# A change to a kernel

A Trainium2 kernel in Tile. Each change is traced through the code before it is run; then its result is given, and at the end why.

## The inputs

From the reference program:

~~~python
D_MODEL = 1024
BATCH = 1
SEQ = 1024
DEPTH = 1
DEC_BATCH = 1
DEC_SEQ = 32
PAST_LEN = 1024
CHUNK = 64
D_ATT = D_MODEL // 2
D_SSM = D_MODEL // 2
D_MIX = D_ATT + D_SSM
N_HEADS = D_ATT // 64
HEAD_DIM = 64
SSM_GROUP = 16
N_SSM_GROUPS = D_SSM // SSM_GROUP
STATE_DIM = 64
Q_BLOCK = 128
EPS = 1e-6
D_IN = 4 * D_ATT + 2 * D_SSM
kernel_name = 'hymba_s5_stickbreaking_stream_step'
~~~

The reference program's inputs, by name, type and shape:

~~~text
x_prompt: float32 [1, 1024, 1024]
x_sample: float32 [1, 32, 1024]
cache_k: float32 [1, 1, 1024, 8, 64]
cache_v: float32 [1, 1, 1024, 8, 64]
state_ssm_re: float32 [1, 1, 32, 64]
state_ssm_im: float32 [1, 1, 32, 64]
ln_g: float32 [1, 1024]
w_in: float32 [1, 1024, 3072]
ssm_a_re: float32 [1, 32, 64]
ssm_a_im: float32 [1, 32, 64]
ssm_log_dt: float32 [1, 32]
ssm_b_re: float32 [1, 32, 64, 16]
ssm_b_im: float32 [1, 32, 64, 16]
ssm_c_re: float32 [1, 32, 16, 64]
ssm_c_im: float32 [1, 32, 16, 64]
ssm_d: float32 [1, 512]
w_glu: float32 [1, 512, 512]
b_glu: float32 [1, 512]
g_att: float32 [1, 512]
g_ssm: float32 [1, 512]
w_out: float32 [1, 1024, 1024]
final_g: float32 [1024]
~~~

## The kernel

This version passes the check below. Parts that the changes do not touch are left out, as marked.

~~~python
import math
from contextlib import ExitStack
import concourse.bass as bass
import concourse.tile as tile
from concourse import mybir
from concourse._compat import with_exitstack
F32 = mybir.dt.float32
F32R = mybir.dt.float32r
BF = mybir.dt.bfloat16
I32 = mybir.dt.int32
AF = mybir.ActivationFunctionType
OP = mybir.AluOpType
D = 1024
TP = 1024
TS = 32
T = TP + TS
H = 8
KT = D // 128
EPS = 1e-6
TC = [(0, 256), (256, 384), (640, 416)]
NM = 416
NCH = 133
NB = 134
# ... lines 24 to 30 stand in the diff
               y_out, kT_out, vT_out, st_out):
    nc = tc.nc
    const = ctx.enter_context(tc.tile_pool(name="const", bufs=1))
    big = ctx.enter_context(tc.tile_pool(name="big", bufs=1))
    wst = ctx.enter_context(tc.tile_pool(name="wst", bufs=2))
    dram = ctx.enter_context(tc.tile_pool(name="dram", bufs=1, space=bass.MemoryType.DRAM))
    psum = ctx.enter_context(tc.tile_pool(name="psum", bufs=1, space=bass.MemoryType.PSUM))
    ctx.enter_context(tc.manual_schedule())
    def pt(tag, n):
        return psum.tile([128, 512], F32, name=tag, tag=tag, bufs=n)
    def p_pj():
        return pt("pj", 2)
    def p_z():
        return pt("z", 3)
    def p_tr():
        return pt("tr", 2)
    def p_pv():
        return pt("pv", 1)
    def act(out, in_, f=AF.Copy, **kw):
        nc.scalar.activation(out, in_, f, **kw)
    def tt(out, a, b, op, eng=None):
        (eng or nc.vector).tensor_tensor(out, a, b, op)
    def ts(out, a, s1, s2, o1, o2=None, eng=None):
        if o2 is None:
            (eng or nc.vector).tensor_scalar(out, a, s1, None, o1)
        else:
            (eng or nc.vector).tensor_scalar(out, a, s1, s2, o1, o2)
    lng = const.tile([128, KT], F32, name="lng")
    nc.sync.dma_start(lng, ln_g)
    xh = big.tile([128, KT, T], F32R, name="xh")
    xl = big.tile([128, KT, T], F32R, name="xl")
# ... lines 62 to 76 stand in the diff
    ident = const.tile([128, 128], F32, name="ident")
    identb = const.tile([128, 128], BF, name="identb")
    maskb = const.tile([128, 160], BF, name="maskb")
    ones = const.tile([128, 128], F32, name="ones")
    nc.vector.memset(ones, 1.0)
    gatt = const.tile([128, 4], F32, name="gatt")
    gssm = const.tile([128, 4], F32, name="gssm")
    bglu = const.tile([128, 4], F32, name="bglu")
    rsA = const.tile([128, 9], F32, name="rsA")
    rsS = const.tile([128, 9], F32, name="rsS")
    Q = {}
    def open_pair0():
        p0 = ctx.enter_context(tc.tile_pool(name="p0", bufs=1))
        Q["A"] = p0.tile([128, TP], F32R, name="qA")
        Q["K"] = p0.tile([128, TP], F32R, name="kA")
        qB[0] = p0.tile([128, TP], F32R, name="qB0")
        kB[0] = p0.tile([128, TP], F32R, name="kB0")
        kL[0] = p0.tile([128, TP], F32R, name="kL0")
        vS[0] = p0.tile([128, 8, 256], F32R, name="vS0")
        for nm in ("BDh", "BDl"):
            Q[nm] = p0.tile([128, 4, 128], F32R, name=nm)
            nc.gpsimd.memset(Q[nm].bitcast(F32), 0.0)
        Q["KSh"] = p0.tile([128, 4, TS], F32R, name="KSh")
        Q["KSl"] = p0.tile([128, 4, TS], F32R, name="KSl")
        Q["VS"] = p0.tile([TS, 4, 256], F32R, name="VS")
        Q["sqA"] = p0.tile([128, T], F32, name="sqA")
    qB, kB, kL, vS = {}, {}, {}, {}
    kvst = ctx.enter_context(tc.tile_pool(name="kvst", bufs=2))
    ssm_d = [dram.tile([128, T], F32, name=f"ssm_d{m}") for m in range(4)]
    att_d = [dram.tile([128, T], F32, name=f"att_d{m}") for m in range(4)]
    def rsqrt(out, src, inv_n, t1, t2):
        ts(t1, src, inv_n, EPS, OP.mult, OP.add)
# ... lines 109 to 112 left out
        ts(t2, t2, -0.5, 1.5, OP.mult, OP.add)
# ... lines 114 to 116 left out
    xin = tc.tile_pool(name="xin", bufs=1, side="right")
    xp = xin.__enter__()
    xr = {}
    def x_load(i):
        t0, n = TC[i]
        xr[i] = xp.tile([128, KT, n], F32, name=f"xr{i}")
        for k in range(0, KT, 4):
            nc.sync.dma_start(xr[i][:, k:k + 4], xTr[:, k:k + 4, t0:t0 + n])
    def x_split(i):
        t0, n = TC[i]
        for k in range(KT):
            c = xh[:, k, t0:t0 + n]
            act(c, xr[i][:, k, :n], scale=lng[:, k:k + 1])
            nc.vector.scalar_tensor_tensor(xl[:, k, t0:t0 + n], xr[i][:, k, :n], lng[:, k:k + 1], c,
                                           OP.mult, OP.subtract)
    def x_sq(i):
        sq = xr[i]
        act(sq, sq, AF.Square)
        tt(sq[:, 0:4], sq[:, 0:4], sq[:, 4:8], OP.add, nc.gpsimd)
        tt(sq[:, 0:2], sq[:, 0:2], sq[:, 2:4], OP.add)
        tt(sq[:, 0], sq[:, 0], sq[:, 1], OP.add)
    def x_rs(i):
        t0, n = TC[i]
        sq = xr[i]
        ps = p_z()
        nc.tensor.matmul(ps[:, :n], ones, sq[:, 0], start=True, stop=True)
        t1 = kvst.tile([128, NM], F32, name="kv_out")
        t2 = kvst.tile([128, NM], F32, name="kv_out")
        rsqrt(rsx[:, t0:t0 + n], ps[:, :n], 1.0 / D, t1[:, :n], t2[:, :n])
    x_load(0)
    w_load(0)
    x_load(1)
    x_load(2)
    nc.sync.dma_start(ident, consts_in[:, 0:128])
    cst = xp.tile([128, 160], F32, name="cst")
    nc.sync.dma_start(cst, consts_in[:, 128:288])
    nc.sync.dma_start(gatt, g_att)
    nc.sync.dma_start(gssm, g_ssm)
    nc.sync.dma_start(bglu, b_glu)
# ... lines 156 to 161 stand in the diff
            f[0] -= 1
        while later and later[0][0] <= 0:
            later.pop(0)[1]()
    def proj(ci, evac):
        wh, wl = hi_t.pop(ci), lo_t.pop(ci)
        for i, (t0, n) in enumerate(TC):
            ps = p_pj()
            for k in range(KT):
# ... lines 170 to 179 stand in the diff
        yield 0.0
        while later:
            yield 0.0
            run_later()
    def scaled(i, t0, n, ps, st):
        o = st.tile([128, NM], F32, name="kv_out")
        tt(o[:, :n], ps[:, :n], rsx[:, t0:t0 + n], OP.mult)
        return o
    def split_q(p, st):
        def evac(i, t0, n, ps):
            m = min(n, TP - t0)
            c = slice(t0, t0 + m)
            qo = scaled(i, t0, n, ps, st)
            qa, qb = Q["A"], qB[p % 2]
            act(qa[0:64, c], qo[0:64, :m])
            act(qb[64:128, c], qo[64:128, :m])
            tt(qa[64:128, c], qo[0:64, :m], qa[0:64, c], OP.subtract)
            tt(qb[0:64, c], qo[64:128, :m], qb[64:128, c], OP.subtract)
            if m < n:
                for hh in range(2):
                    r = slice(64 * hh, 64 * hh + 64)
                    s = 32 * (2 * (p % 2) + hh)
                    act(Q["BDh"][r, p, s:s + 32], qo[r, m:n])
                    tt(Q["BDl"][r, p, s:s + 32], qo[r, m:n], Q["BDh"][r, p, s:s + 32], OP.subtract)
        return evac
    def split_k(p, st):
        def evac(i, t0, n, ps):
            m = min(n, TP - t0)
            c = slice(t0, t0 + m)
            ko = scaled(i, t0, n, ps, st)
            nc.sync.dma_start(kT_out[p * 128:(p + 1) * 128, t0:t0 + n], ko[:, :n])
            ka, kb, kl = Q["K"], kB[p % 2], kL[p % 2]
            act(ka[0:64, c], ko[0:64, :m])
            act(kb[64:128, c], ko[64:128, :m])
            tt(kl[0:64, c], ko[0:64, :m], ka[0:64, c], OP.subtract)
            tt(kl[64:128, c], ko[64:128, :m], kb[64:128, c], OP.subtract)
            act(ka[64:128, c], ko[0:64, :m])
            act(kb[0:64, c], ko[64:128, :m])
            if m < n:
                act(Q["KSh"][:, p], ko[:, m:n])
                tt(Q["KSl"][:, p], ko[:, m:n], Q["KSh"][:, p], OP.subtract)
        return evac
    def split_v(p, st):
        def evac(i, t0, n, ps):
            vo = scaled(i, t0, n, ps, st)
            nc.sync.dma_start(vT_out[p * 128:(p + 1) * 128, t0:t0 + n], vo[:, :n])
            def fin():
                m = min(n, TP - t0)
                nb = m // 128
                pp = p_tr()
                for b in range(nb):
                    nc.tensor.transpose(pp[:, b * 128:(b + 1) * 128], vo[:, b * 128:(b + 1) * 128], ident)
                if m < n:
                    nc.tensor.transpose(pp[0:TS, nb * 128:(nb + 1) * 128], vo[:, m:n], ident)
                b0 = t0 // 128
# ... lines 235 to 241 stand in the diff
            act(dst[:, :, 192 * hh:192 * hh + 64], src[:, :, 64 * hh:64 * hh + 64])
        for hh in range(2):
            tt(dst[:, :, 64 + 64 * hh:128 + 64 * hh], src[:, :, 64 * hh:64 * hh + 64],
               dst[:, :, 192 * hh:192 * hh + 64], OP.subtract)
    def drain(g):
        for _ in g:
# ... lines 248 to 259 stand in the diff
            nc.vector.tensor_copy(identb, ident)
            nc.vector.tensor_copy(maskb, cst)
            xin.__exit__(None, None, None)
            y1 = s1.enter_context(tc.tile_pool(name="y1", bufs=1, side="right"))
            Y1["y"] = y1.tile([128, 4, T], F32, name="y_nat")
            Y1["sq"] = y1.tile([128, T], F32, name="sqS")
            Y1["g"] = y1.tile([128, 4, T], F32, name="tgs")
        s2 = s1.enter_context(ExitStack())
        ss = s2.enter_context(tc.tile_pool(name="ss", bufs=1))
        pin = ss.tile([128, 3, 16], F32, name="pin")
# ... lines 270 to 274 left out
        dst = ss.tile([128, 32], F32, name="dst")
        nc.sync.dma_start(dst, dsk)
# ... lines 277 to 283 left out
        def exp_(out, x, t1, t2):
            ts(t1, x, 1.4426950408889634, MAGIC, OP.mult, OP.add)
            ts(t1, t1, MAGIC, -126.0, OP.subtract, OP.max)
            ts(t1, t1, 127.0, None, OP.min)
            nc.vector.scalar_tensor_tensor(t2, t1, -0.693359375, x, OP.mult, OP.add)
            nc.vector.scalar_tensor_tensor(t2, t1, 2.12194440e-4, t2, OP.mult, OP.add)
            cs = [1.0 / math.factorial(i) for i in range(8, -1, -1)]
            ts(out, t2, cs[0], cs[1], OP.mult, OP.add)
            for c in cs[2:]:
                tt(out, out, t2, OP.mult)
                ts(out, out, c, None, OP.add)
            ts(t1, t1, 127.0, 8388608.0, OP.add, OP.mult)
# ... lines 296 to 298 left out
        def sincos(s_out, c_out, r, t1):
# ... lines 300 to 302 left out
            ts(t1, t1, math.pi / 2, None, OP.add)
            act(c_out, t1, AF.Sin)
        def cm(ore, oim, ar, ai, br, bi, t, eng=None):
            tt(ore, ar, br, OP.mult, eng)
            tt(t, ai, bi, OP.mult, eng)
            tt(ore, ore, t, OP.subtract, eng)
            tt(oim, ar, bi, OP.mult, eng)
            tt(t, ai, br, OP.mult, eng)
            tt(oim, oim, t, OP.add, eng)
        PW = ss.tile([128, 2, 16, 9], F32, name="PW")
        bb = ss.tile([128, 2, 16, 16], F32, name="bb")
        fin = ss.tile([128, 4, 16], F32, name="fin")
        m8, ph, pl = pv(), pv(), pv()
        def params():
# ... lines 317 to 322 left out
            ts(w1, ang, 1.0 / (2 * math.pi), MAGIC, OP.mult, OP.add)
            ts(w1, w1, MAGIC, None, OP.subtract)
# ... lines 325 to 327 left out
            for c in (c1, c2, c3):
                nc.vector.scalar_tensor_tensor(ang, w1, -c, ang, OP.mult, OP.add)
# ... lines 330 to 346 left out
            ts(w1, phi8, MAGIC, MAGIC, OP.add, OP.subtract)
            tt(phi8, phi8, w1, OP.subtract)
            ts(ph, phi8, MAGIC / 4096, MAGIC / 4096, OP.add, OP.subtract)
            tt(pl, phi8, ph, OP.subtract)
# ... lines 351 to 353 left out
            tt(den, w1, w2, OP.add)
            nc.vector.reciprocal(den, den)
            ts(ar1, PW[:, 0, :, 1], -1.0, None, OP.add)
# ... lines 357 to 359 left out
            tt(w1, w1, w2, OP.add)
# ... lines 361 to 363 left out
            tt(w1, w1, w2, OP.subtract)
# ... lines 365 to 370 left out
        def s_tables(m):
            e = nc.gpsimd
            g = slice(4 * m, 4 * m + 4)
# ... lines 374 to 398 left out
            kb = kidx[:, None, :].to_broadcast([128, 4, NB])
# ... lines 400 to 411 left out
        def s_mats(m):
# ... lines 413 to 416 left out
            for r in range(2):
                pp = p_tr()
# ... lines 419 to 460 left out
        def s_states(m):
# ... lines 462 to 473 left out
            dec = ss.tile([128, 4, NB], F32, name="dec")
# ... lines 475 to 479 left out
            n1 = slice(1, NB)
# ... lines 481 to 501 left out
        def s_out(m):
# ... lines 503 to 521 left out
            yd = dram.tile([128, 8, NCH], F32, name="yd", bufs=2)
            nc.sync.dma_start(yd, Y)
            yj = ss.tile([128, 8, NCH], F32, name="uj", bufs=2)
            nc.sync.dma_start(yj, yd.rearrange("(i c) g n -> (c g) i n", c=16))
            nc.gpsimd.tensor_copy(Y1["y"][:, m, 0:TP].rearrange("p (n i) -> p i n", i=8), yj[:, ::-1, 0:128])
            nc.gpsimd.tensor_copy(Y1["y"][:, m, TP:T].rearrange("p (n i) -> p i n", i=8), yj[:, ::-1, 129:133])
        def gs_evac(m):
            def evac(i, t0, n, ps):
                zo = scaled(i, t0, n, ps, kvst)
                tg = Y1["g"][:, m, t0:t0 + n]
                act(tg, zo[:, :n], AF.Sigmoid)
                tt(tg, tg, zo[:, :n], OP.mult)
            return evac
        ev = {}
        def at_step(slot, k, f, *a):
            ev.setdefault((slot, k), []).append((f, a))
        def slot(i, g):
            for k, _ in enumerate(g):
                for f, a in ev.pop((i, k), []):
# ... lines 541 to 557 left out
        for m in range(4):
            slot(m, proj(U0 + m, u_evac(m)))
        slot(4, proj(GS0, gs_evac(0)))
        slot(5, proj(GS0 + 1, gs_evac(1)))
        nc.sync.dma_start(st_out, fin)
        s2.close()
        open_pair0()
        gl = s1.enter_context(tc.tile_pool(name="gl", bufs=1, side="right"))
# ... lines 566 to 568 left out
        def glu_w():
            for k in range(4):
                wgr = gl.tile([128, 512], F32, name="wgr", bufs=2)
                nc.sync.dma_start(wgr, w_glu[:, k])
                act(wgh[:, k], wgr)
                tt(wgl[:, k], wgr, wgh[:, k], OP.subtract)
        def glu_y(i):
# ... lines 576 to 579 left out
            tt(yl[:, :, :n], Y1["y"][:, :, t0:t0 + n], yh[:, :, :n], OP.subtract)
            YH[i] = yh, yl
        def glu(i):
            t0, n = TC[i]
            yh, yl = YH[i]
            for m in range(4):
                ps = p_z()
                for k in range(4):
                    for f, (a, b) in enumerate(((wgh, yh), (wgh, yl), (wgl, yh))):
                        nc.tensor.matmul(ps[:, :n], a[:, k, m * 128:(m + 1) * 128], b[:, k, :n],
                                         start=(k == 0 and f == 0), stop=(k == 3 and f == 2))
                sg = kvst.tile([128, NM], F32, name="kv_out")
                act(sg[:, :n], ps[:, :n], AF.Sigmoid, bias=bglu[:, m:m + 1])
                yv = Y1["y"][:, m, t0:t0 + n]
                tt(yv, yv, sg[:, :n], OP.mult)
                if m == 0:
                    tt(Y1["sq"][:, t0:t0 + n], yv, yv, OP.mult, nc.gpsimd)
                else:
                    tt(sg[:, :n], yv, yv, OP.mult, nc.gpsimd)
                    tt(Y1["sq"][:, t0:t0 + n], Y1["sq"][:, t0:t0 + n], sg[:, :n], OP.add, nc.gpsimd)
# ... lines 600 to 612 left out
        slot(6, proj(GS0 + 2, gs_evac(2)))
        slot(7, proj(GS0 + 3, gs_evac(3)))
        slot(8, proj(Q0, split_q(0, kvst)))
        slot(9, proj(Q0 + 1, split_k(0, kvst)))
        slot(10, proj(Q0 + 2, split_v(0, kvst)))
        def sums(rs, sq):
            pp = p_tr()
# ... lines 620 to 623 left out
            for b in range(9):
                n = min(128, T - 128 * b)
                nc.tensor.matmul(pp[:n, b:b + 1], sq[:, 128 * b:128 * b + n], ones[:, 0:1],
                                 start=True, stop=True)
            nc.vector.tensor_copy(s_[:, 0:8], pp[:, 0:8])
            nc.vector.tensor_copy(s_[0:TS, 8:9], pp[0:TS, 8:9])
            rsqrt(rs, s_, 1.0 / 512, a_, b_)
        sums(rsS, Y1["sq"])
    s3 = ctx.enter_context(ExitStack())
    at = s3.enter_context(tc.tile_pool(name="at", bufs=1))
    qB[1] = at.tile([128, TP], F32R, name="qB1")
    kB[1] = at.tile([128, TP], F32R, name="kB1")
    kL[1] = at.tile([128, TP], F32R, name="kL1")
    vS[1] = at.tile([128, 8, 256], F32R, name="vS1")
    NC_ = 2
# ... lines 639 to 650 stand in the diff
    SC = 1.0 / 8.0
    def z_tile(mms, width, dst, mask):
        ps = p_z()
        for i, (a, b, nn) in enumerate(mms):
            nc.tensor.matmul(ps[:, :nn], a, b, start=(i == 0), stop=(i == len(mms) - 1 and mask is None))
        if mask is not None:
# ... lines 657 to 693 stand in the diff
        pend = None
        nblk = 2 * (j + 1)
        vs = vS[p % 2]
        cnt = [0]
        def pv_mm(blocks, wh, wl):
            for kb, c0 in blocks:
                for w in (wh, wl):
                    nc.tensor.matmul(pvt[:, 0:256], vs[:, kb, 128 * h:128 * h + 128], w[:, c0:c0 + 256],
                                     start=(cnt[0] == 0), stop=(cnt[0] == 2 * nblk - 1))
                    cnt[0] += 1
            return len(blocks) * 2 * 262 / 2.4
        for kp in range(j + 1):
            last = kp == j
            pp = p_tr()
            k0, k1 = 2 * kp, 2 * kp + 1
            if last:
                lay = [(bb_, k1, 128), (ba, k0, 256), (bb_, k0, 384)]
                blocks = [(k1, 0), (k0, 256)]
            else:
                lay = [(ba, k0, 0), (bb_, k0, 128), (ba, k1, 256), (bb_, k1, 384)]
# ... lines 714 to 720 stand in the diff
            pend = (blocks, wh, wl)
        yield pv_mm(*pend)
        combine(pvt, h, 256, attT[p][64 * h:64 * h + 64, 256 * j:256 * j + 256])
        if h == 1 and j == 3:
            flags.add(f"att{p}")
        yield 0.0
    def combine(pvt, h, n, dst):
        main = slice(64 * h, 64 * h + 64)
        oth = slice(64 - 64 * h, 128 - 64 * h)
        tmp = at.tile([128, 256], F32, name="pv_tmp")
        act(tmp[main, :n], pvt[oth, :n])
        tt(dst, pvt[main, :n], tmp[main, :n], OP.add)
    def chain(*gs):
# ... lines 734 to 825 stand in the diff
            tt(s[:, c], a, a, OP.mult, nc.gpsimd)
        else:
            t = kvst.tile([128, NM], F32, name="kv_out")
            n = c.stop - c.start
# ... lines 830 to 840 stand in the diff
            nc.vector.scalar_tensor_tensor(a, a, gatt[:, p:p + 1], sg[:, :m], OP.mult, OP.mult)
            nc.sync.dma_start(att_d[p][:, t0:t0 + m], a)
            if m < n:
                nc.vector.tensor_copy(tgaS[:, p], sg[:, m:n])
        return evac
    def gate_sample(p):
        a = attS[:, p]
# ... lines 848 to 854 stand in the diff
    def need(f):
        yield f
    def weave(main, fill):
        wait = [None, False]
        def step():
            if wait[0] is not None:
                if wait[0] not in flags:
                    return None
                wait[0] = None
            try:
                c = next(fill)
            except StopIteration:
                wait[1] = True
                return None
            if isinstance(c, str):
                wait[0] = c
                return 0.0
            return c
        have = 0.0
        for c in main:
            if isinstance(c, str):
                while c not in flags:
                    assert step() is not None, c
                have = 0.0
                continue
            have = min(have + c * ratio[0], 4000.0)
            while have > 0 and not wait[1]:
                d = step()
                if d is None:
                    break
# ... lines 885 to 910 stand in the diff
    s3.close()
    with ExitStack() as s4:
        ou = s4.enter_context(tc.tile_pool(name="ou", bufs=2))
        gf = ou.tile([128, D], F32, name="gf", bufs=1)
        nc.sync.dma_start(gf, bass.AP(tensor=final_g.tensor, offset=final_g.offset, ap=[[0, 128], [1, D]]))
        def blk(b):
            return min(128, T - 128 * b), slice(128 * b, min(T, 128 * b + 128))
        O, X, S = {}, {}, {}
        def load(b):
            n, tsl = blk(b)
            O[b] = ou.tile([128, 8, 128], F32, name="o", bufs=3)
            for m in range(4):
                nc.sync.dma_start(O[b][:, 4 + m, :n], ssm_d[m][:, tsl])
            for m in range(4):
                nc.sync.dma_start(O[b][:, m, :n], att_d[m][:, tsl])
            X[b] = ou.tile([128, D], F32, name="xx", bufs=3)
            nc.sync.dma_start(X[b][:n], xn[tsl])
        def split(b):
            n, _ = blk(b)
            S[b] = ou.tile([128, 8, 128], F32R, name="oh"), ou.tile([128, 8, 128], F32R, name="ol")
            for h in (1, 0):
                c = slice(4 * h, 4 * h + 4)
                act(S[b][0][:, c, :n], O[b][:, c, :n])
                tt(S[b][1][:, c, :n], O[b][:, c, :n], S[b][0][:, c, :n], OP.subtract)
        load(0)
        load(1)
        split(0)
        for b in range(9):
            n, tsl = blk(b)
            if b + 2 < 9:
                load(b + 2)
            oh, ol = S.pop(b)
            xx = X.pop(b)
            y = ou.tile([128, D], F32, name="y")
            for hf in range(2):
                cs = slice(512 * hf, 512 * hf + 512)
                for br, rs in ((1, rsS), (0, rsA)):
                    ps = p_z() if br else p_pj()
                    for k in range(4):
                        kk = 4 * br + k
                        for f, (a, w) in enumerate(((oh, xh), (ol, xh), (oh, xl))):
                            nc.tensor.matmul(ps[:n], a[:, kk, :n], w[:, kk, cs],
                                             start=(k == 0 and f == 0), stop=(k == 3 and f == 2))
                    nc.vector.scalar_tensor_tensor(y[:n, cs], ps[:n], rs[:n, b:b + 1],
                                                   (xx if br else y)[:n, cs], OP.mult, OP.add)
# ... lines 956 to 958 left out
            sq = ou.tile([128, D], F32, name="sqy")
            nc.scalar.activation(sq[:n], y[:n], AF.Square, accum_out=s2_[:n, 0:1])
            rsqrt(s2_[:n, 1:2], s2_[:n, 0:1], 1.0 / D, s2_[:n, 2:3], s2_[:n, 3:4])
            nc.vector.scalar_tensor_tensor(y[:n], y[:n], s2_[:n, 1:2], gf[:n], OP.mult, OP.mult)
            nc.sync.dma_start(y_out[tsl], y[:n])
def _layout(i):
    import numpy as np
    f = np.float32
    A = {k: np.asarray(v) for k, v in i.items()}
    x = np.concatenate([A["x_prompt"][0], A["x_sample"][0]], 0)
    perm = np.concatenate([m * 128 + np.arange(128).reshape(8, 16).T.reshape(-1) for m in range(4)])
    w = A["w_in"][0]
# ... lines 971 to 976 left out
    w_in = np.stack([a.reshape(8, 128, 128).transpose(1, 0, 2) for a in order])
    w_glu = A["w_glu"][0][perm][:, perm].reshape(4, 128, 512).transpose(1, 0, 2)
    wo = A["w_out"][0]
    w_out = np.concatenate([wo[:512], wo[512:][perm]], 0).reshape(8, 128, 1024).transpose(1, 0, 2)
    col = lambda a: a.reshape(-1, 128).T
    pair = lambda a: a.reshape(16, 2, 64).transpose(1, 2, 0).reshape(128, 16)
    prm = np.stack([pair(A["ssm_a_re"][0]), pair(A["ssm_a_im"][0]),
                    pair(np.repeat(A["ssm_log_dt"][0][:, None], 64, 1))], 1)
    h0 = np.stack([pair(A["state_ssm_re"][0, 0]), pair(A["state_ssm_im"][0, 0])], 1)
    pairc = lambda a: a.reshape(16, 2, 64, 16).transpose(1, 2, 0, 3).reshape(128, 16, 16)
    bmat = np.stack([pairc(A["ssm_b_re"][0]), pairc(A["ssm_b_im"][0])], 1)
    ct = [A[n][0].transpose(0, 2, 1) for n in ("ssm_c_re", "ssm_c_im")]
# ... lines 989 to 993 left out
    dsk[112:128] = A["ssm_d"][0].reshape(32, 16).T
# ... lines 995 to 1000 left out
    return {
        "xT": x.T, "xn": x, "w_in": w_in, "ln_g": col(A["ln_g"][0]),
        "kcT": A["cache_k"][0, 0].reshape(1024, 512).T, "vc": A["cache_v"][0, 0].reshape(1024, 512),
        "w_glu": w_glu, "b_glu": col(A["b_glu"][0][perm]), "w_out": w_out,
        "g_att": col(A["g_att"][0]), "g_ssm": col(A["g_ssm"][0][perm]), "final_g": A["final_g"],
# ... lines 1006 to 1008 left out
_OUTS = [("y_out", (T, D)), ("kT_out", (512, T)), ("vT_out", (512, T)), ("st_out", (128, 4, 16))]
def kernel(**inputs):
    import numpy as np
    import concourse.bacc as bacc
    from concourse.bass_utils import run_bass_kernel_spmd
    nc = bacc.Bacc("TRN2", target_bir_lowering=False, num_devices=1)
    arrays, args = {}, []
    for name, a in _layout(inputs).items():
        a = np.ascontiguousarray(a)
        arrays[f"in_{name}"] = a
        args.append(nc.dram_tensor(f"in_{name}", a.shape, mybir.dt.from_np(a.dtype), kind="ExternalInput").ap())
    for name, shape in _OUTS:
        args.append(nc.dram_tensor(name, shape, F32, kind="ExternalOutput").ap())
# ... lines 1022 to 1024 left out
    y, kT, vT, st = (np.asarray(r[n]) for n, _ in _OUTS)
    heads = lambda a, n: a.T.reshape(1, 1, n, 8, 64)
    state = lambda a: a.reshape(2, 64, 16).transpose(2, 0, 1).reshape(1, 1, 32, 64)
    out = (y[:TP][None], y[TP:][None], heads(kT[:, :TP], TP), heads(vT[:, :TP], TP),
           state(st[:, 0]), state(st[:, 1]), heads(kT[:, TP:], TS), heads(vT[:, TP:], TS),
           state(st[:, 2]), state(st[:, 3]))
    return tuple(np.ascontiguousarray(a) for a in out)
~~~

## The check

Each version is built for the chip and then run in the instruction-level simulator with its race detector on. The run must end, and the outputs must be finite and agree with the reference within bounds. A version can fail by a data race, a semaphore race, a deadlock, NaN or inf, wrong values, a read of memory that it has not written, or a refusal by the build. The simulator fills memory that was never written with NaN and refuses most reads of bytes that still belong to an earlier tile. Tile gives a tile its slot at its first write; tiles of one tag take their slots in the order in which the code first writes them, while other ready work may be reordered; a deadlock over slots is found when the kernel is built. The race detector takes semaphore waits and drains, with what follows from them, as order. Queue order serves between TensorE's matmuls and transposes, except in the row-tile case below; on another engine it does not order a compute instruction's write after an earlier compute instruction's read, whatever the distance. It also counts as data races, when nothing orders them, two engines on one PSUM bank and 32-partition quadrant, reads included; two matmuls from different row tiles of one tiling mode into one bank and quadrant; and two Pool instructions in which different Q7 cores both read or both write the same 16 partitions, the cores being counted from each operand's start partition. A wait on an engine's compute instruction covers its earlier compute instructions. Most reads of SBUF or PSUM bytes last written under another tensor's name are refused, padding included.

## Change 1, to the kernel above

~~~diff
--- before.py
+++ after.py
@@ -24,7 +24,8 @@
 MAGIC = 12582912.0
 NEG = -1e30
 CW = 1057
-RATIO = (1.2, 1.5, 1.3, 0.8)
+RATIO = (0.55, 1.1, 1.1, 1.1, 1.1, 1.1, 1.1, 0.7)
+VIRT = 1500.0
 @with_exitstack
 def hymba_step(ctx, tc, xT, xn, w_in, ln_g, kcT, vc, w_glu, b_glu, w_out, g_att, g_ssm, final_g,
                prm, h0, bmat, cvec, cbd, dsk, consts_in,
@@ -62,15 +63,17 @@
     raw_t, hi_t, lo_t = {}, {}, {}
     NWC = 24
     def w_load(ci):
-        r = wst.tile([128, KT, 128], F32, name="w_raw", bufs=1)
-        nc.scalar.dma_start(r, w_in[ci])
+        r = wst.tile([128, KT // 2, 128], F32, name="w_raw", bufs=1)
+        nc.scalar.dma_start(r, w_in[ci // 2][:, KT // 2 * (ci % 2):KT // 2 * (ci % 2 + 1)])
         raw_t[ci] = r
     def w_split(ci, eng=None):
-        h = wst.tile([128, KT, 128], F32R, name="w_hi")
-        l = wst.tile([128, KT, 128], F32R, name="w_lo")
+        if ci % 2 == 0:
+            hi_t[ci // 2] = wst.tile([128, KT, 128], F32R, name="w_hi")
+            lo_t[ci // 2] = wst.tile([128, KT, 128], F32R, name="w_lo")
+        c = slice(KT // 2 * (ci % 2), KT // 2 * (ci % 2 + 1))
+        h, l = hi_t[ci // 2][:, c], lo_t[ci // 2][:, c]
         act(h, raw_t[ci])
         tt(l, raw_t.pop(ci), h, OP.subtract, eng or nc.gpsimd)
-        hi_t[ci], lo_t[ci] = h, l
     U0, GS0, Q0 = 0, 4, 8
     QKV = {0: 8, 1: 11, 2: 15, 3: 19}
     GA = {0: 14, 1: 18, 2: 22, 3: 23}
@@ -156,6 +159,8 @@
     w_split(0, nc.vector)
     w_load(1)
     x_split(0)
+    w_split(1, nc.vector)
+    w_load(2)
     later = []
     def run_later():
         for f in list(later):
@@ -170,10 +175,10 @@
                 for a, b, f in ((wh, xh, 0), (wh, xl, 1), (wl, xh, 2)):
                     nc.tensor.matmul(ps[:, :n], a[:, k], b[:, k, t0:t0 + n],
                                      start=(k == 0 and f == 0), stop=(k == KT - 1 and f == 2))
-                if k == 5 and i == 0 and ci + 1 < NWC:
-                    w_split(ci + 1)
-                if k == 2 and i == 1 and ci + 2 < NWC:
-                    w_load(ci + 2)
+                if i < 2 and k == 4 and ci + 1 < NWC:
+                    w_split(2 * ci + 2 + i)
+                if k == 1 and i and 2 * ci + 2 + i < 2 * NWC:
+                    w_load(2 * ci + 2 + i)
                 yield 3 * (n + 6) / 2.4
                 run_later()
             evac(i, t0, n, ps)
@@ -235,7 +240,7 @@
                 stack_v(vS[p % 2][:, b0:b0 + nb], pp[:, :nb * 128].rearrange("p (b c) -> p b c", b=nb))
                 if m < n:
                     stack_v(Q["VS"][:, p:p + 1], pp[0:TS, nb * 128:(nb + 1) * 128].rearrange("p (b c) -> p b c", b=1))
-            later.append([2, fin])
+            later.append([5, fin])
         return evac
     def stack_v(dst, src):
         for hh in range(2):
@@ -248,12 +253,13 @@
             pass
     def wout_gen():
         for k in range(KT):
-            r = wst.tile([128, D], F32, name="w_raw", bufs=1)
-            nc.scalar.dma_start(r, w_out[:, k])
-            yield 1500.0
-            act(xh[:, k, 0:D], r)
-            tt(xl[:, k, 0:D], r, xh[:, k, 0:D], OP.subtract, nc.gpsimd)
-            yield 1500.0
+            for c in (slice(0, 512), slice(512, 1024)):
+                r = wst.tile([128, 512], F32, name="w_raw", bufs=1)
+                nc.scalar.dma_start(r, w_out[:, k, c])
+                yield 900.0
+                act(xh[:, k, c], r)
+                tt(xl[:, k, c], r, xh[:, k, c], OP.subtract, nc.gpsimd)
+                yield 900.0
     with ExitStack() as s1:
         Y1 = {}
         def open_y1():
@@ -639,12 +645,10 @@
     cbuf = [at.tile([128, CW], F32, name=f"cb{i}") for i in range(NC_)]
     for c in cbuf:
         nc.vector.memset(c[:, CW - 1:CW], 1.0)
-    lastH = at.tile([128, 512], F32R, name="lastH")
-    lastL = at.tile([128, 512], F32R, name="lastL")
-    nc.vector.memset(lastH[:, 0:128].bitcast(F32), 0.0)
-    nc.vector.memset(lastL[:, 0:128].bitcast(F32), 0.0)
     n_c = [0]
     attT = {}
+    flags = set()
+    ratio = [1.0]
     attS = at.tile([128, 4, TS], F32, name="attS")
     tgaS = at.tile([128, 4, TS], F32, name="tgaS")
     tga = {}
@@ -657,37 +661,51 @@
             nc.tensor.matmul(ps[:, width - mask.shape[1]:width], identb, mask, start=False, stop=True)
         act(dst[0], ps[:, :width], AF.Sigmoid, scale=-SC)
         act(dst[1], ps[:, :width], AF.Sigmoid, scale=SC)
-    def s1_tile(p, h, t):
-        n = 128 * (t + 1)
-        nm = 256 * (t // 2 + 1)
-        c = cbuf[n_c[0] % NC_]
+    def beta(n):
+        if n <= 512:
+            return at.tile([128, 512], F32, name="betaS", bufs=2)
+        return at.tile([128, CW - 1], F32, name="betaL", bufs=4)
+    def c_tile():
         n_c[0] += 1
-        be = at.tile([128, CW - 1], F32, name="beta", bufs=4)
+        return cbuf[n_c[0] % NC_]
+    def s1_unit(p, h, j, out):
         q = Q["A"] if h == 0 else qB[p % 2]
         k = Q["K"] if h == 0 else kB[p % 2]
         r = slice(64 * h, 64 * h + 64)
-        o = CW - 1 - n
-        qs = slice(128 * t, 128 * t + 128)
-        for s0 in range(0, nm, 512):
-            e = min(s0 + 512, nm)
-            w = min(e, n) - s0
-            mms = [(q[:, qs], k[:, s0:e], e - s0), (q[r, qs], kL[p % 2][r, s0:e], e - s0)]
-            z_tile(mms, w, (c[:, o + s0:o + s0 + w], be[:, s0:s0 + w]), maskb[:, 0:128] if s0 + w == n else None)
-            yield 2 * (e - s0 + 6) / 2.4 + 55
-        return c, be, n
+        nm = 256 * (j + 1)
+        fin = None
+        for t in (2 * j, 2 * j + 1):
+            n = 128 * (t + 1)
+            c, be = c_tile(), beta(n if t % 2 else n + 128)
+            out.append(be)
+            o = CW - 1 - n
+            qs = slice(128 * t, 128 * t + 128)
+            for s0 in range(0, nm, 512):
+                e = min(s0 + 512, nm)
+                w = min(e, n) - s0
+                mms = [(q[:, qs], k[:, s0:e], e - s0), (q[r, qs], kL[p % 2][r, s0:e], e - s0)]
+                z_tile(mms, w, (c[:, o + s0:o + s0 + w], be[:, s0:s0 + w]),
+                       maskb[:, 0:128] if s0 + w == n else None)
+                if fin is not None:
+                    s1_fin(*fin)
+                    fin = None
+                yield 2 * (e - s0 + 6) / 2.4 + 55
+            fin = c, be, n
+        s1_fin(*fin)
     def s1_fin(c, be, n):
         o = CW - 1 - n
         cc = c[:, o:CW - 1]
         nc.vector.tensor_tensor_scan(cc[:, ::-1], cc[:, ::-1], cc[:, ::-1], 1.0, OP.mult, OP.bypass)
         tt(be[:, :n], be[:, :n], c[:, o + 1:CW], OP.mult)
-    def wt_split(pp, c0, n, last=False):
-        if last:
-            wh, wl = lastH, lastL
-        else:
-            wh = at.tile([128, 512], F32R, name="wth", bufs=2)
-            wl = at.tile([128, 512], F32R, name="wtl", bufs=2)
-        act(wh[:, c0:n], pp[:, c0:n])
-        tt(wl[:, c0:n], pp[:, c0:n], wh[:, c0:n], OP.subtract)
+    def w_tiles():
+        return (at.tile([128, 512], F32R, name="wth", bufs=3), at.tile([128, 512], F32R, name="wtl", bufs=3))
+    def wt_split(pp, c0, n, nk=128):
+        wh, wl = w_tiles()
+        if c0:
+            for w in (wh, wl):
+                nc.gpsimd.memset(w[:, 0:c0].bitcast(F32), 0.0)
+        act(wh[:nk, c0:n], pp[:nk, c0:n])
+        tt(wl[:nk, c0:n], pp[:nk, c0:n], wh[:nk, c0:n], OP.subtract)
         return wh, wl
     def s3_unit(p, h, j, ba, bb_):
         pvt = p_pv()
@@ -714,7 +732,7 @@
                 blocks = [(k0, 0), (k1, 256)]
             for b, kb, c0 in lay:
                 nc.tensor.transpose(pp[:, c0:c0 + 128], b[:, 128 * kb:128 * kb + 128], ident)
-            wh, wl = wt_split(pp, 128 if last else 0, 512, last)
+            wh, wl = wt_split(pp, 128 if last else 0, 512)
             yield 121 * len(lay)
             if pend is not None:
                 yield pv_mm(*pend)
@@ -734,92 +752,140 @@
         for g in gs:
             r = yield from g
         return r
-    prev = [None]
-    def attn(p):
-        attT[p] = at.tile([128, TP], F32, name="attT", bufs=2)
-        for h in range(2):
-            for j in range(4):
-                st = []
-                for t in (2 * j, 2 * j + 1):
-                    c, be, n = yield from s1_tile(p, h, t)
-                    if h == 0 and t == 7:
-                        flags.add(f"A{p}")
-                    if prev[0] is not None:
-                        g = prev[0]
-                        for i, x in enumerate(g):
-                            yield x
-                            if len(st) == 0 and i >= 2:
-                                break
-                        else:
-                            prev[0] = None
-                    s1_fin(c, be, n)
-                    st.append(be)
-                prev[0] = s3_unit(p, h, j, st[0], st[1])
-    def decode(qd):
-        if prev[0] is not None:
-            yield from prev[0]
-            prev[0] = None
-        c = cbuf[n_c[0] % NC_]
-        n_c[0] += 1
-        be = at.tile([128, CW - 1], F32, name="beta", bufs=4)
-        for seg in range(2):
-            mms = []
-            for pp_ in range(2):
-                p = 2 * qd + pp_
-                kr = at.tile([128, 512], F32, name="kc_raw")
-                nc.sync.dma_start(kr, kcT[p * 128:(p + 1) * 128, seg * 512:seg * 512 + 512])
-                kh = at.tile([128, 512], F32R, name="wth", bufs=2)
-                kl = at.tile([128, 512], F32R, name="wtl", bufs=2)
-                act(kh, kr)
-                tt(kl, kr, kh, OP.subtract)
-                mms += [(Q["BDh"][:, p], kh, 512), (Q["BDl"][:, p], kh, 512), (Q["BDh"][:, p], kl, 512)]
-            z_tile(mms, 512, (c[:, seg * 512:seg * 512 + 512], be[:, seg * 512:seg * 512 + 512]), None)
-            yield 6 * 216
+    def decode_s1(qd, out):
+        c, be = c_tile(), beta(CW - 1)
+        out.append(be)
+        raw = {}
+        def load(i):
+            p = 2 * qd + i % 2
+            raw[i] = at.tile([128, 512], F32, name="kc_raw")
+            nc.sync.dma_start(raw[i], kcT[p * 128:(p + 1) * 128, 512 * (i // 2):512 * (i // 2) + 512])
+        load(0)
+        yield 300.0
+        for i in range(4):
+            p = 2 * qd + i % 2
+            kh, kl = w_tiles()
+            kr = raw.pop(i)
+            act(kh, kr)
+            tt(kl, kr, kh, OP.subtract)
+            if i < 3:
+                load(i + 1)
+            yield 300.0
+            if i % 2 == 0:
+                ps = p_z()
+            bh, bl = Q["BDh"][:, p], Q["BDl"][:, p]
+            for n, (a, b) in enumerate(((bh, kh), (bl, kh), (bh, kl))):
+                nc.tensor.matmul(ps, a, b, start=(i % 2 == 0 and n == 0), stop=(i % 2 == 1 and n == 2))
+            if i % 2:
+                sg = slice(512 * (i // 2), 512 * (i // 2) + 512)
+                act(c[:, sg], ps, AF.Sigmoid, scale=-SC)
+                act(be[:, sg], ps, AF.Sigmoid, scale=SC)
+            yield 3 * 216.0
         mms = []
-        for pp_ in range(2):
-            p = 2 * qd + pp_
-            mms += [(Q["BDh"][:, p], Q["KSh"][:, p], 32), (Q["BDl"][:, p], Q["KSh"][:, p], 32), (Q["BDh"][:, p], Q["KSl"][:, p], 32)]
+        for p in (2 * qd, 2 * qd + 1):
+            bh, bl, kh, kl = Q["BDh"][:, p], Q["BDl"][:, p], Q["KSh"][:, p], Q["KSl"][:, p]
+            mms += [(bh, kh, 32), (bl, kh, 32), (bh, kl, 32)]
         z_tile(mms, 32, (c[:, 1024:1056], be[:, 1024:1056]), maskb[:, 128:160])
-        yield 7 * 55
+        yield 7 * 55.0
         s1_fin(c, be, CW - 1)
-        wT = []
+    def decode_s3(qd, be):
+        vst = vS[1]
+        raw = {}
+        def load(i):
+            g, p = i // 2, 2 * qd + i % 2
+            raw[i] = at.tile([128, 4, 128], F32, name="kc_raw")
+            nc.sync.dma_start(raw[i], vc[512 * g:512 * g + 512, p * 128:(p + 1) * 128]
+                              .rearrange("(b k) c -> k b c", k=128))
+        load(0)
+        yield 300.0
         for g in range(3):
+            nb = 4 if g < 2 else 1
+            nk = 128 if g < 2 else TS
             pp = p_tr()
+            for b in range(nb):
+                k0 = 512 * g + 128 * b
+                nc.tensor.transpose(pp[0:nk, b * 128:b * 128 + 128], be[:, k0:k0 + nk], ident)
+            wh, wl = wt_split(pp, 0, 128 * nb, nk=nk)
+            yield 121.0 * nb
             if g < 2:
-                for b in range(4):
-                    kb = 4 * g + b
-                    nc.tensor.transpose(pp[:, b * 128:b * 128 + 128], be[:, 128 * kb:128 * kb + 128], ident)
-                wh = at.tile([128, 512], F32R, name="wth", bufs=2)
-                wl = at.tile([128, 512], F32R, name="wtl", bufs=2)
-                act(wh, pp)
-                tt(wl, pp, wh, OP.subtract)
+                for i in (2 * g, 2 * g + 1):
+                    stack_v(vst[:, 4 * (i % 2):4 * (i % 2) + 4], raw.pop(i))
+                    if i < 3:
+                        load(i + 1)
+                    yield 300.0
+            pvt = p_pv()
+            for i in range(4):
+                pp_, h = divmod(i, 2)
+                for b in range(nb):
+                    v_ = (vst[:, 4 * pp_ + b] if g < 2 else Q["VS"][:, 2 * qd + pp_])[:, 128 * h:128 * h + 128]
+                    for n, w in enumerate((wh, wl)):
+                        nc.tensor.matmul(pvt[:, 32 * i:32 * i + 32], v_, w[0:nk, 128 * b + 32 * i:128 * b + 32 * i + 32],
+                                         start=(b == 0 and n == 0), stop=(b == nb - 1 and n == 1))
+            yield 8.0 * nb * 30
+            dst = attS[:, 2 * qd:2 * qd + 2]
+            tmp = at.tile([128, 2, 32], F32, name="pv_tmp")
+            pv4 = pvt[:, 0:128].rearrange("p (a h q) -> p h a q", h=2, q=32)
+            for h in range(2):
+                main, oth = slice(64 * h, 64 * h + 64), slice(64 - 64 * h, 128 - 64 * h)
+                act(tmp[main], pv4[oth, h])
+                o = dst[main] if g == 0 else tmp[main]
+                tt(o, pv4[main, h], tmp[main], OP.add)
+            if g:
+                tt(dst, dst, tmp, OP.add)
+            yield 200.0
+        flags.add(f"dec{qd}")
+    def pipeline():
+        units = []
+        for p in range(4):
+            for h in range(2):
+                units += [(p, h, j) for j in (3, 0, 2, 1)]
+            if p % 2:
+                units.append(("dec", p // 2))
+        live = []
+        def tail(u, out):
+            if u[0] == "dec":
+                yield from decode_s3(u[1], out[0])
             else:
-                nc.tensor.transpose(pp[0:TS, 0:128], be[:, 1024:1056], ident)
-                wh = at.tile([TS, 128], F32R, name="dwh2")
-                wl = at.tile([TS, 128], F32R, name="dwl2")
-                act(wh, pp[0:TS, 0:128])
-                tt(wl, pp[0:TS, 0:128], wh, OP.subtract)
-            wT.append((wh, wl))
-            yield 500
-        for pp_ in range(2):
-            p = 2 * qd + pp_
-            vst = vS[1]
-            for g in range(2):
-                vr = at.tile([128, 4, 128], F32, name="kc_raw")
-                nc.sync.dma_start(vr, vc[512 * g:512 * g + 512, p * 128:(p + 1) * 128]
-                                  .rearrange("(b k) c -> k b c", k=128))
-                stack_v(vst[:, 4 * g:4 * g + 4], vr)
-            for h in range(2):
-                hs = 32 * (2 * pp_ + h)
-                pvt = p_pv()
-                for kb in range(9):
-                    g, b = divmod(kb, 4)
-                    for i, w in enumerate(wT[g]):
-                        v_ = vst[:, kb, 128 * h:128 * h + 128] if kb < 8 else Q["VS"][:, p, 128 * h:128 * h + 128]
-                        nc.tensor.matmul(pvt[:, 0:TS], v_, w[:, b * 128 + hs:b * 128 + hs + 32],
-                                         start=(kb == 0 and i == 0), stop=(kb == 8 and i == 1))
-                yield 18 * 55
-                combine(pvt, h, TS, attS[64 * h:64 * h + 64, p])
+                yield from s3_unit(*u, *out)
+        for i, u in enumerate(units + [None, None]):
+            out = []
+            if u is None:
+                first = iter(())
+                n1 = 0
+            elif u[0] == "dec":
+                first = decode_s1(u[1], out)
+                n1 = 10
+            else:
+                p, h, j = u
+                if (h, j) == (0, 3):
+                    yield f"qkv{p}"
+                    attT[p] = at.tile([128, TP], F32, name="attT", bufs=2)
+                ratio[0] = RATIO[2 * p + h]
+                first = s1_unit(p, h, j, out)
+                n1 = 2 * (1 + j // 2)
+            second, n3 = iter(()), 0
+            if len(live) == 2 or u is None:
+                v = live.pop(0)
+                second = tail(*v)
+                n3 = 11 if v[0][0] == "dec" else v[0][2] + 3
+            a = b = 0
+            e1 = e3 = False
+            yield VIRT
+            while not (e1 and e3):
+                if not e1 and (e3 or a * n3 <= b * n1):
+                    a += 1
+                    x = next(first, None)
+                    e1 = x is None
+                else:
+                    b += 1
+                    x = next(second, None)
+                    e3 = x is None
+                if x is not None:
+                    yield x
+            if u is not None:
+                live.append((u, out))
+                if u[0] != "dec" and u[1:] == (0, 1):
+                    flags.add(f"A{u[0]}")
     def add_sq(p, c, a):
         s = Q["sqA"]
         if p == 0:
@@ -830,11 +896,18 @@
             tt(t[:, :n], a, a, OP.mult, nc.gpsimd)
             tt(s[:, c], s[:, c], t[:, :n], OP.add, nc.gpsimd)
     def ga_evac(p, st):
+        if p == 3:
+            tga[3] = wst.tile([128, TP], F32, name="tga", tag="w_hi")
         def evac(i, t0, n, ps):
             m = min(n, TP - t0)
             zo = scaled(i, t0, n, ps, st)
             sg = st.tile([128, NM], F32, name="kv_out")
             act(sg[:, :n], zo[:, :n], AF.Sigmoid)
+            if p == 3:
+                tt(tga[3][:, t0:t0 + m], sg[:, :m], zo[:, :m], OP.mult)
+                if m < n:
+                    tt(tgaS[:, p], sg[:, m:n], zo[:, m:n], OP.mult)
+                return
             tt(sg[:, :n], sg[:, :n], zo[:, :n], OP.mult)
             a = attT[p][:, t0:t0 + m]
             add_sq(p, slice(t0, t0 + m), a)
@@ -848,7 +921,6 @@
         add_sq(p, slice(TP, T), a)
         nc.vector.scalar_tensor_tensor(a, a, gatt[:, p:p + 1], tgaS[:, p], OP.mult, OP.mult)
         nc.sync.dma_start(att_d[p][:, TP:T], a)
-    flags = set()
     def flag(f):
         flags.add(f)
         yield 0.0
@@ -885,26 +957,24 @@
                 have -= d
         while not wait[1]:
             assert step() is not None or wait[1]
-    ratio = [1.0]
-    def set_ratio(r):
-        ratio[0] = r
-        yield 0.0
-    fills, mains = [], []
-    for p in range(4):
-        if p < 3:
-            b = QKV[p + 1]
-            if p == 2:
-                fills += [need("dec0")]
-            fills += [proj(b, split_v(p + 1, kvst)), need(f"A{p}"), proj(b + 1, split_q(p + 1, kvst)),
-                      proj(b + 2, split_k(p + 1, kvst)), flag(f"qkv{p + 1}")]
-        fills += [need(f"att{p}"), proj(GA[p], ga_evac(p, kvst))]
-        mains += [need(f"qkv{p}"), set_ratio(RATIO[p])]
+    fills = []
+    for p in range(3):
+        b = QKV[p + 1]
+        if p:
+            fills += [need(f"att{p - 1}"), proj(GA[p - 1], ga_evac(p - 1, kvst))]
         if p == 2:
-            mains += [decode(0), flag("dec0")]
-        mains += [attn(p)]
+            fills += [need("dec0")]
+        fills += [proj(b, split_v(p + 1, kvst)), need(f"A{p}"), proj(b + 1, split_q(p + 1, kvst)),
+                  proj(b + 2, split_k(p + 1, kvst)), flag(f"qkv{p + 1}")]
+    fills += [need("att2"), proj(GA[2], ga_evac(2, kvst)), proj(GA[3], ga_evac(3, kvst)), wout_gen()]
     flags.add("qkv0")
-    fills.append(wout_gen())
-    weave(chain(*mains, decode(1)), chain(*fills))
+    weave(pipeline(), chain(*fills))
+    for t0 in range(0, TP, 256):
+        c = slice(t0, t0 + 256)
+        a = attT[3][:, c]
+        add_sq(3, c, a)
+        nc.vector.scalar_tensor_tensor(a, a, gatt[:, 3:4], tga[3][:, c], OP.mult, OP.mult)
+        nc.sync.dma_start(att_d[3][:, c], a)
     for p in range(4):
         gate_sample(p)
     sums(rsA, Q["sqA"])
~~~

### Trace

1. The diff, hunk by hunk.
- RATIO gets eight entries, and VIRT = 1500.0 is new.
- `w_load`/`w_split` work on halves [128,4,128] of tags w_raw, w_hi and w_lo.
- The prologue adds `w_split(1)` and `w_load(2)`. `proj` moves its splits and loads.
- The `later` delay goes from 2 to 5. `wout_gen` works on 512-column halves.
- lastH/lastL go; flags and ratio move up.
- `s1_unit`, `beta` (betaS 2 slots, betaL 4), `c_tile`, `w_tiles` (3 slots) and the memset in `wt_split` are new.
- attn and decode become `decode_s1`, `decode_s3` and `pipeline`, with a new j order.
- `ga_evac` gets a p == 3 path through tga[3], under tag w_hi.
- The fills are reordered, and a final loop gates attT[3].

2. Weight halves. The prologue loads 0, splits 0, loads 1, splits 1, loads 2. In proj(0), i=0 k=4 splits half 2, i=1 k=1 loads 3, i=1 k=4 splits 3, and i=2 k=1 loads 4. proj(1) i=0 k=4 then splits 4. In the middle, proj(11) splits 24, loads 25, splits 25, loads 26. At proj(22), 46 is split, 47 is loaded and split, and 48 fails `< 2 * NWC`. At proj(23), `ci + 1 < NWC` is false and 49 is not loaded. Every raw half is popped before the next load takes the single slot.

3. Order of weight blocks. The fills run 11, 12, 13, then 14 (GA[0]), 15 to 17, 18, 19 to 21, 22, 23. That is consecutive, so each `hi_t.pop(ci)` finds its entry.

4. tga[3]. Its size is 1024*4 = 4096 bytes, equal to a w_hi tile. Its first write is at evac 0 of block 23, when only block 23 holds a w_hi slot. The chunks write 256 + 384 + 384 = 1024 columns, all that the last loop reads. tgaS[:, 3] is written at i=2. This closes.

5. The c buffers. In `s1_unit` the second tile's first z_tile writes the other cbuf before `s1_fin` of the first. Two buffers suffice, and column 1056 keeps its 1.0, since writes end at o + n = 1056.

6. Beta slots. Units per head run j = 3, 0, 2, 1, and the tail of unit i-2 runs beside stage one of unit i. For betaL, j=3 and j=2 hold 2 + 2 = 4, which fits. For betaS, unit 3 (j=1) starts beside the tail of unit 1 (j=0), which still holds both slots. With a = b = 0 the test `a * n3 <= b * n1` lets `first` go first, so the new betaS write stands one step ahead of unit 1's transposes in the code. Does that lock? The write sits on ScalarE. The three transposes on TensorE need only unit 1's finished betas and a tr bank, and nothing in that write. They all come in the tail's first step. Ready work on another engine may pass, so the slot can be freed. The second betaS write comes after that step. No certain cycle is seen, but a risk remains if the builder keeps strict code order under `manual_schedule`.

7. PSUM. Only one tail runs at a time, because the inner loop ends both generators, so the single pv slot is never wanted twice. The z bank that `decode_s1` holds across a yield has no rival group in it. In `decode_s3` the groups in one pv bank use disjoint columns and run one after another. Each is complete before the next start clears bits, so the data stands.

8. The memset in `wt_split` is on GpSimd into SBUF, columns 0:128. It supplies the zeros that block (k1, 0) reads. This is legal and written first.

9. Flags. What does "att{p}" now promise? `s3_unit` still ends with `if h == 1 and j == 3: flags.add(f"att{p}")`. Formerly j ran 0 to 3, so this was the last tail of the pair. Now `for j in (3, 0, 2, 1)` makes it the first tail of h=1. For p=0 the units are 4=(1,3), 5=(1,0), 6=(1,2), 7=(1,1). Their tails run in iterations 6, 7, 8 and 9. So att0 is set in iteration 6, with attT[0] rows 64:128 unwritten for columns 0:256, 512:768 and 256:512.

10. Can the fill arrive that early? It must end blocks 11 to 13 for qkv1, which unit 8 demands. The next fills are `need("att0")`, already satisfied, and proj(14) with `ga_evac(0)`. One proj costs 8*327 + 8*487 + 8*527, about 10.7 us, so three need about 32 us. Main gives about 15.3*0.55 + 19.7*1.1 = 30 us over iterations 0 to 7. The fill is therefore caught up at unit 8 and starts block 14 there.

11. From unit 8, evac 0 comes after 2.6 us of fill. It reads columns 0:256, complete since iteration 7. Evac 1 comes after 2.6 + 3.9 = 6.5 us and reads `attT[0][:, 256:640]`. Iteration 8 yields 1500 + 1947 + about 2640 = 6.1 us, times 1.1 = 6.7. Iteration 9 adds about 3.8*1.1 = 4.1, and its tail's `combine` for j=1, writing rows 64:128 of columns 256:512, comes at its end, near 10.8 us. Evac 1 is thus emitted some 4 us of fill before that combine.

12. Does a dependency rescue it? Tile orders accesses as the code issues them. The read is issued first, so the later combine waits on the read and not the reverse. `add_sq` reads `a` on GpSimd with no writer for those 256 columns in rows 64:128. So these bytes of attT[0] were never written under its name: they are NaN or belong to an earlier tile. The ungated combine afterwards would also leave att_d wrong.

13. Pairs 1 and 2 carry the same early flag. Pair 3 is gated after the weave, so it is safe.

14. Weighing. The premature att flag is fixed by emission order and so holds on every schedule. The betaS order could only stop the build if it closed a cycle with the code order kept under `manual_schedule`. The forecast is a refused read of unwritten attT bytes, with NaN as its other face.

Verdict before the run: it reads memory that it has not written, or goes out of bounds (chance of passing: 6 in 100).

### Result

The version read memory that it had not written, or went out of bounds.

~~~text
RuntimeError: Attempt to read data for sbuf tensor attT_2457 (id: 247) accessed memory that's potentially conflicting with
  - yl_2000 (line 584, id: 209)
~~~

## Trying a fix

Steps 9 to 12 found it: attT_2457 (id 247) is the tile `ga_evac` reads too early. yl_2000 (line 584, id 209) is the earlier tenant whose bytes remain there. The flag must follow the last tail, j == 1; that also protects vS[p % 2] from `split_v`.

~~~diff
--- before.py
+++ after.py
@@ -740,5 +740,5 @@
         yield pv_mm(*pend)
         combine(pvt, h, 256, attT[p][64 * h:64 * h + 64, 256 * j:256 * j + 256])
-        if h == 1 and j == 3:
+        if h == 1 and j == 1:
             flags.add(f"att{p}")
         yield 0.0
~~~

With j == 1, att0, att1 and att2 are set in iterations 9, 17 and 26, after every `combine` of their pair. qkv1, qkv2 and qkv3 are demanded at units 8, 17 and 25 and need only att flags already set, so no assertion should fire. No space is added. The fills move later, so transposes from `fin` may fall beside a waiting betaS write and exhaust the two tr slots. That deadlock, or a fault not yet reached, is the remaining risk. Chance of passing: 77 in 100.

The patched version passed the check.

The run confirms that `h == 1 and j == 1` closes the refused read; the patched version was not run on a chip. The patch cures the fault; it lets the gate fills of pairs 0, 1 and 2, and the fills queued behind each, start only after that pair's last `combine`. That the reader is in `ga_evac` is a reading, since the message names no instruction. The forecast's "need only att flags already set" leaves out the `A` flags and `dec0`, set in iteration 18. The feared deadlock did not occur.

## Why change 1 failed

The rule comes from the check as given: most reads of bytes that still belong to an earlier tile are refused. Tile tracks accesses as the code issues them, so a later combine cannot hold back this read. Before the change, `for j in range(4)` made `j == 3` the last unit.

A chip would be harmed too: stale bytes would enter `sqA` and `att_d`, and the late combine would land in `attT` only after the DMA to `att_d` had read it, so its values would reach neither. This was not run on one.

The trace in hindsight. Step 9 decided it by asking what `att{p}` still promises under the new j order; steps 10 to 12 followed it to the early read, and these deciding steps hold but for the last sentence of step 12. That sentence lays a wrong `att_d` on the ungated combine, but `ga_evac` issues its DMA before that combine, so `att_d` is wrong through the stale bytes that the DMA stores. Recounted: one `proj` yields 8 × 1342.5 ns = 10.74 us, three yield 32.2. Main supplies about 15.3 × 0.55 + 19.7 × 1.1 = 30.1.

Step 12 left open "NaN or belong to an earlier tile"; the message settles the second, with `yl`. Step 6's doubt about `betaS` slots is settled for this code by the patched version, which keeps the pipeline order and builds; its pass also agrees with the readings of steps 7 and 8. The early flags of pairs 1 and 2 in step 13 are mended by the same line. No deciding step rested on a left-out line.

To carry over. When a change reorders a loop's units, find every flag or condition keyed to an index value that used to mean "last", and check that each consumer waiting on it still comes after all the writes it reads. Tile orders accesses as issued, so it cannot repair a read that the code issues before its write.
